# A change to a kernel

A Trainium2 kernel in raw Bass. Each change is traced through the code before it is run; then its result is given, and at the end why.

## The inputs

From the reference program:

~~~python
D_MODEL = 1024
BATCH = 1
SEQ = 512
DEPTH = 2
N_MIXERS = 2
PLE_DIM = 256
CONV_DIM = D_MODEL
CONV_WIDTH = 31
HEAD_DIM = 64
HEADS_PER_GROUP = 8
DILATION_GROUPS = ((128, 1), (512, 4), (2048, 16))
N_GROUPS = len(DILATION_GROUPS)
QKV_DIM = N_GROUPS * HEADS_PER_GROUP * HEAD_DIM
ATTN_OUT_DIM = HEADS_PER_GROUP * HEAD_DIM
BLOCK = 128
ROPE_THETA = 500000.0
ROT_DIM = HEAD_DIM // 4
EPS = 1e-6
NEG_INF = -1e30
N_CONV_LAYERS = (DEPTH + 1) // 2
N_ATTN_LAYERS = DEPTH // 2
OUT_SCALE = (2.0 * DEPTH) ** -0.5
PLE_SCALE = 0.5
DEPTH_2 = 1
CHUNK = 64
ATT_HEADS = 8
ATT_KV_HEADS = 2
ATT_HEAD_DIM = 64
IDX_HEADS = 8
IDX_HEAD_DIM = 64
TOPK_MAX = 256
Q_BLOCK = 128
MLSTM_HEADS = 4
MLSTM_QK_DIM = 64
MLSTM_V_DIM = 128
CONV_WIDTH_2 = 4
MIX_A = ATT_HEADS * ATT_HEAD_DIM
MIX_B = MLSTM_HEADS * MLSTM_V_DIM
D_FF = 2816
D_IN = sum(SPLIT_WIDTHS)
_drawn_inputs = setup_inputs
def setup_inputs(seed=0):
    out = dict(first_inputs(seed))
    for name, value in second_inputs(seed + 1).items():
        if name != "x":
            out[name + "_2"] = value
    return out
def setup_inputs(seed=0):
    import zlib
    import numpy as np
    out = dict(_drawn_inputs(seed))
    spreads = {}
    factors = {'norm_g': 7.191,
     'conv_dw_b': 5.406,
     'conv_ln_g': 8.0,
     'conv_ln_b': 8.0,
     'attn_q_norm': 8.0,
     'attn_k_norm': 8.0,
     'ple_norm_g': 33.731,
     'ffn1_norm_2': 5.276,
     'mix_norm_2': 3.849,
     'q_norm_2': 94.389,
     'k_norm_2': 92.637,
     'idx_k_norm_2': 112.232,
     'conv_b_2': 28.871,
     'b_i_2': 200.0,
     'b_f_2': 39.472,
     'm_head_norm_2': 64.0,
     'ffn2_norm_2': 23.702}
    for name, (base, spread) in spreads.items():
        noise = np.random.default_rng([zlib.crc32(name.encode()), seed]).standard_normal(out[name].shape)
        drawn = base * np.exp(spread * noise) if base else spread * noise
        out[name] = __import__('jax').numpy.asarray(drawn.astype(out[name].dtype))
    for name, factor in factors.items():
        out[name] = (out[name] * factor).astype(out[name].dtype)
    return out
~~~

## The kernel

This version passes the check below. Parts that the changes do not touch are left out, as marked.

~~~python
from collections import defaultdict
from contextlib import ExitStack, contextmanager
import numpy as np
import concourse.bass as bass
from concourse import mybir
P = 128
S = 512
D = 1024
KC = D // P
RING = 4
AHEAD = 3
EPS = 1e-6
# ... lines 13 to 43 left out
READS = (8, 8, 8, 8, 40, 4, 8, FF, 8, 28, 16, 4, 8, FF, 8)
TILES = (25, 4, 8, 8, 40, 4, 8, 2 * FF, 24, 28, 16, 4, 8, 2 * FF, 24)
TILES0 = [sum(TILES[:n]) for n in range(15)]
READ0 = [4 + sum(READS[:n]) for n in range(15)]
# ... lines 48 to 71 left out
    def up(self, sem, by=1):
# ... lines 73 to 76 left out
        before = dict(self.n)
# ... lines 78 to 90 left out
V_TILES = (7, 8, 9)
SUM_SLOT = {t + 1: n for n, t in enumerate(QK_TILES)}
V_SLOT = {t + 1: g for g, t in enumerate(V_TILES)}
# ... lines 94 to 115 left out
def build(nc, weights, x_in, ple_in, pos_in, params_in, consts_in, masks_in, out, spill):
    ctx = ExitStack()
    with ctx:
# ... lines 119 to 198 left out
        read_out = sem("read_out")
# ... lines 200 to 270 left out
        def begin(k, stage):
            k.n[tile_done], k.n[read_out] = TILES0[stage], READ0[stage]
# ... lines 273 to 276 left out
                if v and s not in (tile_done, read_out, "prep", "tile") and s not in landed + lo_landed:
# ... lines 278 to 357 left out
        def _(sp):
# ... lines 359 to 374 left out
            for m in range(KC):
                sp.wait_ge(read_out, READ0[LAST] + m + 1)
# ... lines 377 to 379 left out
        def _(pool):
# ... lines 381 to 412 left out
            for c in range(4):
                for j in range(SLOTS):
                    if j in QK_TILES:
# ... lines 416 to 418 left out
                        pool.wait_ge(read_out, READ0[4] + SLOTS * c + j + 1)
# ... lines 420 to 429 left out
        def _(act):
# ... lines 431 to 442 left out
                    act.wait_ge(tile_done, k.at("prep", 1 - RING))
# ... lines 444 to 448 left out
            def prep():
                prep_hi()
                prep_low()
            def prep_rates(tiles, **more):
                return {"prep": tiles, **{landed[s]: 4 * tiles for s in range(RING)}}
# ... lines 454 to 483 left out
            def new_x(m, n, hi, gain, made, order=None):
                act.wait_ge(made, k.up(made))
                if hi is not None:
                    for j in range(m, m + n):
                        dst, src = hi[:, j, :], X[:, j, :]
                        if order is not None:
                            dst, src = residues(dst), order(src)
                        act.activation(dst, src, ACT.Copy, scale=col(gain, j)).then_inc(split_hi, 1)
# ... lines 492 to 502 left out
            def ple(hi, gain, order=None):
# ... lines 504 to 506 left out
                for u in range(KC):
# ... lines 508 to 513 left out
                    new_x(u, 1, hi, gain, x_new, order)
            def adds_to_x(parts, hi, gain, squared=True, between=None, keep=False):
                for u in range(KC):
# ... lines 517 to 520 left out
                    if squared:
                        new_x(u, 1, hi, gain, read_out)
# ... lines 523 to 582 left out
                                   scale=col("taps", 32 * c + CONV_W - 1 - t)).then_inc(taps_begun, 1)
                copy(cv_yh[:, c % 2, PAD:PAD + S], cv_a[:, c % 2, :])
                act.activation(cv_yl[:, c % 2, PAD:PAD + S].bitcast(F32R), cv_a[:, c % 2, :], ACT.Copy, scale=-1.0)\
                    .then_inc(y_hi, 1)
                k.up(y_hi)
                prep()
                if c < KC - 1:
                    make_diag(c)
                prep()
                if c < KC - 1:
                    conv_gate(c + 1)
                    prep()
                if c in PLE_AT:
                    m = PLE_AT.index(c)
                    act.wait_ge(ple_loaded, 32)
                    copy(pl_hi[:, m, :], pl_raw[:, m, :])
                    act.activation(pl_lo[:, m, :].bitcast(F32R), pl_raw[:, m, :], ACT.Copy, scale=-1.0)\
                        .then_inc(ple_hi, 1)
                act.wait_ge(tile_done, CONV_DONE["g", c])
                act.activation(cv_G[:, c, :], ps[:, 4, :], ACT.Silu).then_inc(gate_out, 1)
                k.up(gate_out)
            prep()
            prep()
            k.up(y_done, KC)
            stage_end(act, "act", k, 0)
            begin(k, 1)
            def projected(t):
                act.wait_ge(tile_done, k.up(tile_done))
                for q in range(2):
                    at = 4 * (t % 2) + 2 * q
                    src = ps[:, 4 * (t == 2) + 2 * q:4 * (t == 2) + 2 * q + 2, :]
                    dst = pl_P0[:, at:at + 2, :] if t < 2 else (pl_half, pl_raw)[t - 2][:, 2 * q:2 * q + 2, :]
                    copy(dst, src).then_inc(read_out, 1)
                    k.up(read_out)
                if t >= 2:
                    act.wait_ge(read_out, k.at(read_out))
                    act.dma_start(spill[:, 4 * (t - 2):4 * (t - 2) + 4, :], (pl_half, pl_raw)[t - 2][:, :, :])\
                        .then_inc(spilled, 16)
            k.up(pe_out)
            logs()
            act.wait_ge(y_done, k.at(y_done))
            projected(0)
            for c in range(KC):
                act.wait_ge(n_done, k.up(n_done))
                square(cv_Y[:, c, :])
                if c == 3:
                    prep()
            guess(7, 1.0 / D, sq_used, KC)
            for c in range(KC + 1):
                if c < KC:
                    act.wait_ge(tmp_done, k.up(tmp_done))
                    act.activation(sq[:, c % 2, :], tmp[:, c % 2, :], ACT.Silu, bias=col("ln_b", c))\
                        .then_inc(act_out, 1)
                    k.up(act_out)
                if c:
                    split(H_hi[:, c - 1, :], src=cv_Y[:, c - 1, :])
                if c == 1:
                    projected(1)
# ... lines 641 to 647 stand in the diff
            begin(k, 2)
            def angles(u):
                if u == KC - 1:
                    act.wait_ge(angles_done, 2)
# ... lines 652 to 658 stand in the diff
            ple(H_hi, "norm_g1", by_residue)
            stage_end(act, "act", k, 3)
            begin(k, 4)
            act.wait_ge(spilled, 32)
            act.dma_start(at_mask[:, :, :], masks_in).then_inc(mask_loaded, 16)
            k.up(dve_out)
            normed = k.n[n_done]
            def exps(a, n):
                for u in pair_units(n):
                    act.wait_ge(m_done, UNITS * a + u + 1)
                    st, probs = at_st[:, u % 4, :], unit_home(a, u)
                    act.activation(probs, probs, ACT.Exp, bias=st[:, 1:2], accum_out=st[:, 2:3]).then_inc(e_done, 1)
            def turned_out(a, n):
                used = UNITS * a + 2 * n - 2 * (a == 3 and n > 0)
                if used:
                    act.wait_ge(o_done, used)
                for u in pair_units(n):
                    act.wait_ge(t_done, UNITS * a + u + 1)
                    turned = ps[:, turned_bank(u), :]
                    bands = turned[:, 0:2 * (P + HALF_BAND)].rearrange("p (h x) -> p h x", h=2)[:, :, 0:P]
                    home = turned_home(a, u)
                    copy(home[:, 0:NQ * HEAD].rearrange("p (b h q) -> p h b q", h=2, q=QB),
                         bands.rearrange("p h (b q) -> p h b q", q=QB))
                    copy(home[:, NQ * HEAD:PT_COLUMNS], turned[:, WINDOW:S]).then_inc(pt_done, 1)
            def values_out(pair, v):
                act.wait_ge(v_turned, GROUPS * pair + v + 1)
                copy(at_V[:, 3 * (pair % 2) + v, :], ps[:, 1, :]).then_inc(v_copied, 1)
            for c in range(4):
                a = c - 1
                for j in range(SLOTS):
                    if c == 0 and j == 0:
                        prep()
                        logs()
                        guess(4, 1.0 / D)
                    if j - 1 in SUM_SLOT:
                        k.up(sq_used)
                        guess_var()
                    if j == 9:
                        values_out(c, 0)
                        exps(c, 0)
                    if a >= 0:
                        if j < 2:
                            values_out(a, 1 + j)
                        if j in (0, 2, 4, 6):
                            turned_out(a, j // 2)
                        if j in (1, 3, 5):
                            exps(a, (j + 1) // 2)
                        if j == 8:
                            split(at_Yh[:, a, :], 0)
                    if c or j:
                        prep()
                    k.up(tile_done)
                    k.up(read_out)
                    if j == GATE_TILE:
                        act.wait_ge(read_out, k.at(read_out))
                        act.activation(at_SG[:, c % 2, :], at_SG[:, c % 2, :], ACT.Silu).then_inc(gated, 1)
                        k.up(gated)
                        logs()
                    elif j in V_TILES:
                        pass
                    else:
                        if j == 0 and c:
                            act.wait_ge(read_out, k.at(read_out, -1))
                        act.wait_ge(tile_done, k.at(tile_done))
                        raw = at_raw[:, 6 * (c % 2) + QK_TILES.index(j), :]
                        copy(raw, ps[:, slot_bank(j), :]).then_inc(read_out, 1)
                        act.wait_ge(read_out, k.at(read_out))
                        square(raw)
            values_out(3, 1)
            turned_out(3, 0)
            exps(3, 1)
            values_out(3, 2)
# ... lines 731 to 736 stand in the diff
            attention_over(k, unit=(m_done, e_done, t_done, pt_done, o_done), chunk=(n_done,))
            stage_end(act, "act", k, 4)
            begin(k, 5)
# ... lines 740 to 746 stand in the diff
            stage_end(act, "act", k, 6)
            begin(k, 7)
            ffn_up()
            stage_end(act, "act", k, 7)
            begin(k, 8)
            act.wait_ge(restored, 16)
            adds_to_x(3, H_hi, "mix", keep=True)
            stage_end(act, "act", k, 8)
            begin(k, 9)
            prep()
            logs()
            guess(4, 1.0 / D)
            prep()
            for c in range(KC):
                split(N_hi[:, c, :], c % 2)
                if c == 3:
                    prep()
            prep()
            k.up(tile_done, RAW_TILES)
            k.up(read_out, RAW_TILES)
            def exps(u):
                n = P * (SPARSE_UNITS[u][2] + 1)
                act.wait_ge(m_done, k.up(m_done))
                act.activation(ds_P[:, u % 2, 0:n], ds_P[:, u % 2, 0:n], ACT.Exp, bias=ds_st[:, u, 1:2],
                               accum_out=ds_st[:, u, 2:3]).then_inc(e_done, 1)
                k.up(e_done)
            for t in range(13):
                if t == 2:
                    act.wait_ge(small_turned, 1)
                    act.activation(IW[:, :, 0:8], ps[:, 4, :].rearrange("p (b r) -> p b r", r=P)[:, :, 0:8],
                                   ACT.Copy, scale=(HEAD ** -0.5) * (8 ** -0.5)).then_inc(small_copied, 1)
                if t == 2:
                    act.wait_ge(conv_done, t - 1)
                    act.activation(ml_U[:, t - 2, :], ml_h[:, :], ACT.Silu).then_inc(xc_done, 1)
                if t == 6:
                    act.wait_ge(gates_in, 1)
                    logs()
                    link(act.activation(ml_m[0:MH, :], ml_g[:, 1, :], ACT.Abs))
                    link(act.activation(ml_m[0:MH, :], ml_m[0:MH, :], ACT.Exp, scale=-1.0))
                    act.activation(ml_m[0:MH, :], ml_m[0:MH, :], ACT.Ln, bias=1.0).then_inc(logs_done, 1)
                if t == IDX_TILE + 2:
                    guess(4, 1.0 / HEAD, sq_used)
                if t == 10:
                    act.wait_ge(small_turned, 2)
                    copy(ml_cT[:, :, 0:4], ps[:, 4, 0:16].rearrange("p (b h) -> p b h", h=4)).then_inc(small_copied, 1)
                if t == 12:
                    act.wait_ge(v_turned, V0 + 1)
                    copy(ml_U[:, 4, :], ps[:, 5, :]).then_inc(v_copied, 1)
                if t > RAW_TILES:
                    prep()
                if t >= 10:
                    n = P * (t - 8)
                    for h in range(8):
                        act.wait_ge(pe_out, k.up(pe_out))
                        if h >= 2 or t > 10:
                            act.wait_ge(dve_out, k.up(dve_out))
                        act.activation(ds_P[:, h % 2, 0:n], ps[:, 6 + h % 2, 0:n], ACT.Relu).then_inc(act_out, 1)
# ... lines 804 to 915 left out
            begin(k, 11)
            for m in range(4):
                act.activation(gate_a(2 * m, 2), gate_a(2 * m, 2), ACT.Sigmoid).then_inc(gated, 1)
                k.up(gated)
            for m in range(4):
                prep()
                act.wait_ge(tmp_done, k.up(tmp_done))
                copy(m_hi[:, 2 * m:2 * m + 2, :], mb[:, 2 * m:2 * m + 2, :]).then_inc(split_hi, 1)
                k.up(split_hi)
                if m == 1:
                    act.dma_start(X[:, 4:8, :], spill[:, 4:8, :]).then_inc(x_back, 16)
            stage_end(act, "act", k, 11)
            begin(k, 12)
            adds_to_x(1, H_hi, "ffn2")
            stage_end(act, "act", k, 12)
            begin(k, 13)
            ffn_up()
            stage_end(act, "act", k, 13)
            begin(k, 14)
            adds_to_x(3, None, None, squared=False)
            stage_end(act, "act", k, 14)
        @block.vector
        def _(dve):
            k = Counts()
            k.up(x_summed)
            def link(instr):
                instr.then_inc(dve_chain, 1)
                dve.wait_ge(dve_chain, k.up(dve_chain))
            def prep():
                k.up("prep")
            def prep_rates(tiles):
                return {"prep": tiles}
            def newton(bank, scale, to, made=None, times=1):
                k.up(x_totalled if made is None else made, times)
                dve.wait_ge(ln_done, k.up(ln_done))
                link(dve.tensor_scalar(var[:, :], ps[:, bank, :], scale, EPS, ALU.mult, ALU.add))
                dve.wait_ge(r0_done, k.up(r0_done))
                refine(to)
            def refine(to):
                link(dve.tensor_tensor(to[:, :], r0[:, :], r0[:, :], ALU.mult))
                link(dve.scalar_tensor_tensor(to[:, :], to[:, :], -0.5, var[:, :], ALU.mult, ALU.mult))
                dve.scalar_tensor_tensor(to[:, :], to[:, :], 1.5, r0[:, :], ALU.add, ALU.mult).then_inc(rs_done, 1)
                dve.wait_ge(rs_done, k.up(rs_done))
            def head_var(bank):
                dve.wait_ge(sq_used, k.up(sq_used))
                dve.scalar_tensor_tensor(var[:, :], ps[:, bank, :], 1.0 / HEAD, ex[:, :], ALU.mult, ALU.add)\
                    .then_inc(var_done, 1)
                dve.wait_ge(var_done, k.up(var_done))
            def head_newton():
                dve.wait_ge(r0_done, k.up(r0_done))
                refine(rs)
            def sum_x(n=1):
                dve.wait_ge(x_squared, k.up(x_squared))
                for j in range(n):
                    src = r0[:, :] if n == 1 else sq[:, j, :]
                    instr = dve.tensor_tensor(var[:, :], var[:, :], src, ALU.add)
                    if j < n - 1:
# ... lines 973 to 979 stand in the diff
                        dst, src, high = lo[:, j, :], X[:, j, :], hi[:, j, :].bitcast(F32)
                        if order is not None:
                            dst, src, high = residues(dst), order(src), residues(high)
# ... lines 983 to 989 stand in the diff
                dve.wait_ge(made, k.up(made))
            def split(dst, src, hi):
                dve.wait_ge(split_hi, k.up(split_hi))
                dve.tensor_tensor(dst, src, hi.bitcast(F32), ALU.subtract).then_inc(split_lo, 1)
                k.up(split_lo)
            def normed(gain, hi=H_hi, lo=H_lo, between=()):
                for c in range(KC + 1):
                    if c < KC:
                        if c >= 2:
                            dve.wait_ge(split_lo, k.at(split_lo))
                        dve.scalar_tensor_tensor(tmp[:, c % 2, :], X[:, c, :], col(gain, c), rx[:, :], ALU.mult,
                                                 ALU.mult).then_inc(tmp_done, 1)
                        k.up(tmp_done)
                    if c:
                        split(lo[:, c - 1, :], tmp[:, (c - 1) % 2, :], hi[:, c - 1, :])
                    if c in between:
                        between[c]()
            def ple(pl_P, hi, lo, gain, order=None):
                prep()
                newton(4, 1.0 / D, rx)
                link(dve.memset(var[:, :], 0.0))
                for u in range(KC):
                    if u:
                        prep()
                    v = u % 2
                    dve.wait_ge(tile_done, k.up(tile_done))
                    dve.tensor_tensor(tmp[:, v, :], ps[:, bank_of(k.n["prep"] - AHEAD - 1), :], rx[:, :], ALU.mult)\
# ... lines 1017 to 1026 stand in the diff
                    link(dve.memset(var[:, :], 0.0))
                def aside(u):
                    for _ in range(parts):
                        prep()
                    if u and squared:
                        split_x(u - 1, 1, hi, lo, gain)
                    if between is not None:
                        between(u)
                for u in range(KC):
                    bank = bank_of(k.n["prep"] - AHEAD) if parts == 1 else u % 4
                    if u < len(moved):
                        bank += moved[u]
                    first = parts == 1 and u < KC - 1
                    if not first:
                        aside(u)
                    dve.wait_ge(tile_done, k.up(tile_done, parts))
                    add_x(u, 1, ps[:, bank:bank + 1, :], scale, read_out)
                    if first:
                        aside(u)
                if squared:
                    split_x(KC - 1, 1, hi, lo, gain)
            def ffn_up():
                newton(4, 1.0 / D, rx)
                with k.repeat(dve, FF // 2, {scaled: 2, read_out: 2, tmp_done: 2, gated: 2, split_hi: 2, split_lo: 2,
                                             tile_done: 4, **prep_rates(4)}) as i:
                    for j in range(2):
                        prep()
                        dve.wait_ge(tile_done, k.up(tile_done))
                        dve.tensor_tensor(sq[:, j, :], ps[:, bank_of(k.n["prep"] - AHEAD - 1), :], rx[:, :],
                                          ALU.mult).then_inc(scaled, 1)
                        k.up(scaled)
                        prep()
                        dve.wait_ge(tile_done, k.up(tile_done))
                        dve.tensor_tensor(tmp[:, j, :], ps[:, bank_of(k.n["prep"] - AHEAD - 1), :], rx[:, :],
                                          ALU.mult).then_inc(read_out, 1)
                        dve.wait_ge(read_out, k.up(read_out))
                        dve.wait_ge(gated, k.up(gated))
                        dve.tensor_tensor(tmp[:, j, :], sq[:, j, :], tmp[:, j, :], ALU.mult).then_inc(tmp_done, 1)
                        k.up(tmp_done)
                        split(chunk(mid_lo, 2 * i + j), tmp[:, j:j + 1, :], chunk(mid_hi, 2 * i + j))
            for _ in range(4):
                dve.drain().then_inc(read_out, 1)
            dve.drain().then_inc(x_summed, 1)
            begin(k, 0)
            for y in (cv_yh, cv_yl):
                dve.memset(y[:, :, 0:PAD].bitcast(F32), 0.0)
            dve.memset(ones, 1.0).then_inc(ones_made, 1)
            for q, t in ((0, cv_a), (1, cv_acc)):
                dve.wait_ge(x_loaded[q], 16)
                x = X[:, 2 * q:2 * q + 2, :]
                link(dve.tensor_tensor(t[:, :, :], x, x, ALU.mult))
                dve.tensor_tensor(t[:, 0, :], t[:, 0, :], t[:, 1, :], ALU.add).then_inc(first_summed, 1)
            prep()
            prep()
            dve.wait_ge(par_loaded, 16)
            newton(7, 1.0 / D, rx, first_totalled)
            normed("norm_g0")
            prep()
# ... lines 1085 to 1111 left out
                        dve.wait_ge(taps_begun, 2 * c + n + 1)
                        continue
                    w = col("taps", 32 * c + CONV_W - 1 - t)
                    acc = running_sums(c)[:, n % 2, t:S]
                    if n > 3:
                        dve.wait_ge(dve_chain, k.at(dve_chain, -1))
                    dve.scalar_tensor_tensor(acc, a[:, 0:S - t], w, acc, ALU.mult, ALU.add).then_inc(dve_chain, 1)
                    k.up(dve_chain)
            add_sums(KC - 1)
            add_diag(KC - 1)
            for _ in range(TILES[0] + AHEAD - 1 - k.n["prep"]):
                prep()
            k.up(gate_out, KC)
            stage_end(dve, "dve", k, 0)
            begin(k, 1)
            dve.wait_ge(pe_out, k.up(pe_out))
            for c in range(KC):
                dve.scalar_tensor_tensor(cv_Y[:, c, :], ps[:, 6, :], -1.0 / D, cv_Y[:, c, :], ALU.mult, ALU.add)\
                    .then_inc(n_done, 1)
                k.up(n_done)
                if c in (3, 6):
                    prep()
            prep()
            newton(7, 1.0 / D, rs, sq_used, KC)
            for c in range(KC + 2):
                if c < KC:
                    dve.scalar_tensor_tensor(tmp[:, c % 2, :], cv_Y[:, c, :], col("ln_g", c), rs[:, :], ALU.mult,
                                             ALU.mult).then_inc(tmp_done, 1)
                    k.up(tmp_done)
                if 0 <= c - 1 < KC:
                    dve.wait_ge(act_out, k.up(act_out))
                    dve.tensor_tensor(cv_Y[:, c - 1, :], sq[:, (c - 1) % 2, :], cv_G[:, c - 1, :], ALU.mult)\
                        .then_inc(tmp_done, 1)
                    k.up(tmp_done)
                if c >= 2:
                    split(H_lo[:, c - 2, :], cv_Y[:, c - 2, :], H_hi[:, c - 2, :])
                if c == 3:
                    prep()
            k.up(read_out, 8)
            stage_end(dve, "dve", k, 1)
            begin(k, 2)
            def angles(u):
                ang, n, part = rp[:, 1, :], rp[:, 2, :], rp[:, 3, :]
                if u == 1:
                    dve.wait_ge(pos_loaded, 16)
                    link(dve.tensor_copy(residues(part), by_residue(rp[:, 0, :].bitcast(I32))))
                    link(dve.tensor_scalar(ang, part, col("inv_freq"), None, ALU.mult))
                if u in (2, 4):
                    dst, turn = ((at_C[:, :], 0.0), (rp[:, 4, :], 0.25))[u == 4]
                    link(dve.tensor_scalar(n, ang, 1.0 / (2 * np.pi), turn, ALU.mult, ALU.add))
                    link(dve.tensor_scalar(n, n, ROUND, None, ALU.add))
                    link(dve.tensor_scalar(n, n, ROUND, None, ALU.subtract))
                    link(dve.scalar_tensor_tensor(dst, n, -TURN[0], ang, ALU.mult, ALU.add))
                if u in (3, 5):
                    dst, shift = ((at_C[:, :], 0.0), (rp[:, 4, :], float(np.pi / 2)))[u == 5]
                    link(dve.tensor_scalar(dst, dst, shift, None, ALU.add))
                    for turn_part in TURN[1:]:
                        link(dve.scalar_tensor_tensor(dst, n, -turn_part, dst, ALU.mult, ALU.add))
                    dve.tensor_scalar(dst, dst, PI, -PI, ALU.min, ALU.max).then_inc(angles_done, 1)
            prep()
            adds_to_x(1, 1.0, G_hi, G_lo, "ple_g0", between=angles, moved=(4, 4))
            stage_end(dve, "dve", k, 2)
            begin(k, 3)
            ple(pl_P0, H_hi, H_lo, "norm_g1", by_residue)
            stage_end(dve, "dve", k, 3)
            begin(k, 4)
            dve.wait_ge(spilled, 32)
            dve.wait_ge(angles_used, 2)
            dve.memset(at_pair[:, :, :], 0.0)
            for j in range(2):
                link(dve.tensor_tensor(at_st[:, 0, j:j + 1], col(("q_pair", "k_pair")[j]), col("turn"), ALU.mult))
            dve.tensor_scalar(at_T[:, 0, :], at_C[:, :], col("k_norm"), None, ALU.mult)
            dve.tensor_scalar(at_T[:, 1, :], at_S[:, :], at_st[:, 0, 1:2], None, ALU.mult)
            link(dve.tensor_scalar(at_C[:, :], at_C[:, :], col("q_norm"), None, ALU.mult))
            link(dve.tensor_scalar(at_S[:, :], at_S[:, :], at_st[:, 0, 0:1], None, ALU.mult))
            dve.drain().then_inc(dve_out, 1)
            k.up(dve_out)
            def gate(a):
                dve.wait_ge(o_done, UNITS * (a + 1))
                dve.wait_ge(gated, silus + a + 1)
                dve.tensor_tensor(by_residue(tmp[:, 0, :]), residues(ps[:, 6, :]), residues(at_SG[:, a % 2, :]),
                                  ALU.mult)\
                    .then_inc(tmp_done, 1)
                k.up(tmp_done)
                split(at_Yl[:, a, :], tmp[:, 0, :], at_Yh[:, a, :])
            def masked_pair(a, n):
                if a == 0 and n == 0:
                    dve.wait_ge(mask_loaded, 16)
                dve.wait_ge(s_done, PAIRS * a + n + 1)
                for u in pair_units(n):
                    st = at_st[:, u % 4, :]
                    link(dve.tensor_tensor_reduce(
                        out=unit_home(a, u), in0=ps[:, score_bank(a, u), :], in1=at_mask[:, unit_rows(u)[1], :],
                        scale=HEAD ** -0.5, scalar=TAKEN, op0=ALU.add, op1=ALU.max, accum_out=st[:, 0:1]))
                    dve.tensor_scalar(st[:, 1:2], st[:, 0:1], -1.0, None, ALU.mult).then_inc(m_done, 1)
            def normal_pair(a, n):
                for u in pair_units(n):
                    st, probs = at_st[:, u % 4, :], unit_home(a, u)
                    dve.wait_ge(e_done, UNITS * a + u + 1)
                    link(dve.reciprocal(st[:, 3:4], st[:, 2:3]))
                    dve.tensor_scalar(probs, probs, st[:, 3:4], None, ALU.mult).then_inc(p_done, 1)
            silus = k.n[gated]
            k.up(gated, 4)
            for c in range(4):
                a = c - 1
                for j in range(SLOTS):
                    pair = (c, 0) if j == 9 else (a, (j + 1) // 2) if a >= 0 and j in (1, 3, 5) else None
                    if j - 1 in SUM_SLOT:
                        head_var(1)
                    if pair is not None:
                        masked_pair(*pair)
                    prep()
                    if c == 0 and j == 0:
                        newton(4, 1.0 / D, rx)
                        link(dve.tensor_scalar(ex[:, :], var[:, :], EPS, None, ALU.mult))
                    if j - 1 in SUM_SLOT:
                        head_newton()
                    if pair is not None:
                        normal_pair(*pair)
                    if j - 1 in SUM_SLOT:
# ... lines 1232 to 1265 left out
            for m in range(4):
                if m == 3:
                    split_x(4, 2, G_hi, G_lo, "ple_g1")
# ... lines 1269 to 1272 left out
                if m:
                    split_x(6 if m == 3 else 2 * m - 2, 2, G_hi, G_lo, "ple_g1")
# ... lines 1275 to 1389 left out
            for s_ in range(15):
# ... lines 1391 to 1424 left out
                if s_ - 1 in HEAD_SUMS:
                    kind, m = HEAD_SUMS[s_ - 1]
                    head_newton()
                    if kind == "c":
                        src, gain = dsa_chunk(m)
                        dve.scalar_tensor_tensor(src, src, col(gain), rs[:, :], ALU.mult, ALU.mult)\
# ... lines 1431 to 1506 left out
        def _(pe):
# ... lines 1508 to 1528 left out
            def two_tiles(banks, hi, lo, arriving, order, first_done=None):
# ... lines 1530 to 1532 left out
                for which, b in order:
# ... lines 1534 to 1538 left out
                    for q, (w, x) in enumerate(((wh, hi), (wh, lo), (wl, hi))):
# ... lines 1540 to 1573 left out
            def blocks(hi, lo, n=KC, at=0, first=0):
                return [(first + b, hi[:, at + b, :], lo[:, at + b, :]) for b in range(n)]
            def single(hi, lo, arriving=None, least=0, between=None):
                pe.wait_ge(read_out, max(least, k.at(read_out, -3)))
                tile([(bank_of(k.n["tile"]), True, True, blocks(hi, lo))], arriving, between=between)
                k.up(read_out)
            def pair(hi, lo, arriving=None):
                pe.wait_ge(read_out, k.at(read_out, -1))
                for n in range(2):
                    tile([(bank_of(k.n["tile"]), True, True, blocks(hi, lo))], None if n else arriving)
# ... lines 1584 to 1598 left out
            def ple(hi, lo, late, filling, least=(0,) * KC):
                pe.wait_ge(read_out, max(least[1], k.at(read_out, -2)))
                two_tiles([bank_of(k.n["tile"] + n) for n in range(2)], hi, lo, arrivals(), held_back(late, filling), norm)
                k.up(read_out, 2)
                for u in range(2, KC):
                    single(hi, lo, None, least[u])
# ... lines 1605 to 1615 left out
            def up():
# ... lines 1617 to 1623 left out
                with k.repeat(pe, FF // 2 - 1, {"tile": 4, read_out: 2, **{lo: 16 for lo in lo_landed}}):
# ... lines 1625 to 1645 left out
            for c in range(KC):
                if c + 1 < KC:
                    a = 2 * ((c + 1) % 2)
                    if c:
                        pe.wait_ge(read_out, READ0[0] + c)
# ... lines 1651 to 1680 left out
            project(0, 0, READ0[1])
# ... lines 1682 to 1694 left out
            project(1, 0, READ0[1] + 2)
            pe.wait_ge(rs_done, k.at(rs_done))
            project(2, 4, READ0[1])
            project(3, 0, READ0[1] + 4)
            stage_end(pe, "pe", k, 1)
            begin(k, 2)
            pe.wait_ge(read_out, READ0[1] + 6)
            two_tiles((4, 5), H_hi, H_lo, arrivals(), by_turns())
            k.up(read_out, 2)
            for u in range(2, KC):
                single(H_hi, H_lo, None, READ0[2] if u < 6 else 0)
# ... lines 1706 to 1745 left out
                mm.then_inc(s_done, 1)
            def two_values(a, first):
                if first == 0:
                    pe.wait_ge(v_copied, GROUPS * (a + 1))
                    if a:
                        pe.wait_ge(split_lo, gated_out + a)
                pe.wait_ge(pt_done, UNITS * a + first + 2)
                r = unit_rows(first)[1]
                for b in (4, 5, 0, 1, 2, 3):
                    for u in (first, first + 1):
                        rows = unit_rows(u)[0]
                        g, v = (0, b) if b < 4 else (b - 3, r)
                        q0, q1 = BAND[b]
                        mm = pe.matmul(ps[rows, 6, r * P + q0:r * P + q1],
                                       at_V[:, 3 * (a % 2) + g, v * P + rows.start:v * P + rows.stop],
                                       turned_home(a, u)[:, BAND_AT[b]:BAND_AT[b] + q1 - q0], start=b == 4, stop=b == 3,
                                       skip_group_check=True)
                        if b == 3:
                            mm.then_inc(o_done, 1)
            def turn_probs(a, u):
                pe.wait_ge(p_done, UNITS * a + u + 1)
                probs = unit_home(a, u)
                for n, b in enumerate((1, 0, 2, 3)):
                    mm = pe.transpose(ps[:, turned_bank(u), n * P:(n + 1) * P], probs[:, b * P:(b + 1) * P], ident)
                mm.then_inc(t_done, 1)
            def turn_pair(a, n):
                if UNITS * a + 2 * n:
                    pe.wait_ge(pt_done, UNITS * a + 2 * n)
                for u in pair_units(n):
                    turn_probs(a, u)
            def turn_values(c, g):
                pe.wait_ge(read_out, k.at(read_out, 0 if (c, g) == (3, 2) else -1))
                if g == 0:
                    pe.wait_ge(var_done, len(QK_TILES) * (c + 1))
                else:
                    pe.wait_ge(v_copied, GROUPS * c + g)
                for b in range(NQ):
                    v = value_rows(c, g)
                    mm = pe.transpose(ps[:, 1, b * P:(b + 1) * P], v[:, b * P:(b + 1) * P], ident)
                mm.then_inc(v_turned, 1)
            def first_projection(n, pairs):
                s = (k.n["tile"] + n // 2) % RING
                for b in pairs:
                    at = (4 * (n % 2) + b) * P
                    wh, wl = w_hi[:, s, at:at + P], w_lo[:, s, at:at + P].bitcast(F32R)
                    for q, (w, x) in enumerate(((wh, at_Yh), (wh, at_Yl), (wl, at_Yh))):
                        mm = pe.matmul(ps[:, n, :], w, x[:, b, :], start=b == 0 and q == 0, stop=b == 3 and q == 2,
                                       skip_group_check=True)
                return mm
            for c in range(4):
                a = c - 1
                for j in range(SLOTS):
                    first = c == 0 and j == 0
                    pe.wait_ge(read_out, k.at(read_out, -1))
                    tile([(slot_bank(j), True, True, blocks(H_hi, H_lo))], arrivals() if first else None)
                    k.up(read_out)
                    if first:
                        pe.wait_ge(x_summed, k.at(x_summed))
# ... lines 1804 to 1809 stand in the diff
                        if c == 3:
                            pair_scores(3, 1)
                        turn_pair(c, 0)
                    if a >= 0:
                        if j in (0, 2, 4):
                            pair_scores(a, 1 + j // 2)
                        if j in (1, 3, 5):
                            two_values(a, j - 1)
                            turn_pair(a, (j + 1) // 2)
                        if j == 6:
# ... lines 1820 to 1827 stand in the diff
                            pe.wait_ge(var_done, n)
                        if j == 1 and c:
                            pe.wait_ge(v_copied, GROUPS * c)
                        sum_squares(0, 1, 1, head_ones)
            pe.wait_ge(read_out, k.at(read_out, -1))
            for n in range(2):
                s = (k.n["tile"] + n) % RING
                pe.wait_ge(lo_landed[s], k.n[lo_landed[s]] + 16)
            first_projection(0, range(3))
            turn_values(3, 2)
            pair_scores(3, 2)
            two_values(3, 0)
            turn_pair(3, 1)
            pair_scores(3, 3)
            first_projection(1, range(3))
            turn_pair(3, 2)
            two_values(3, 2)
            turn_pair(3, 3)
            two_values(3, 4)
            two_values(3, 6)
            attention_over(k, unit=(m_done, p_done, t_done, pt_done, o_done), pair=(s_done,), chunk=(r0_done, rs_done, n_done, var_done))
            k.up(split_lo, 4)
            stage_end(pe, "pe", k, 4)
            begin(k, 5)
            for n in (2, 3):
                first_projection(n, range(3))
            pe.wait_ge(split_lo, k.at(split_lo))
            for n in range(4):
                mm = first_projection(n, (3,))
                if n % 2:
                    mm.then_inc(tile_done, 1)
            for _ in range(2):
                k.up(lo_landed[k.n["tile"] % RING], 16)
                k.up("tile")
                k.up(read_out)
            for m in range(2, 4):
                pe.wait_ge(read_out, k.at(read_out, -1))
                tile([(2 * (m % 2) + n, True, True, blocks(at_Yh, at_Yl, n=4, first=4 * n)) for n in range(2)])
                k.up(read_out)
            squared(4)
            k.up(split_lo, KC)
            stage_end(pe, "pe", k, 5)
            begin(k, 6)
            ple(G_hi, G_lo, 4, 4, [READ0[6] - 1] * 2 + [READ0[6]] * 2 + [0] * 4)
            stage_end(pe, "pe", k, 6)
            begin(k, 7)
            up()
            stage_end(pe, "pe", k, 7)
            begin(k, 8)
            down(READ0[8], bank_of(TILES0[8] - 2))
            squared()
            k.up(split_lo, KC)
            stage_end(pe, "pe", k, 8)
            begin(k, 9)
            def turn_values(h, bank):
                pe.wait_ge(read_out, k.at(read_out, -1))
                if h:
                    pe.wait_ge(v_copied, V0 + h)
                for b in range(NQ):
                    mm = pe.transpose(ps[:, bank, b * P:(b + 1) * P], ml_U[:, 4 + h, b * P:(b + 1) * P], ident)
                mm.then_inc(v_turned, 1)
# ... lines 1889 to 1905 left out
            for t in range(13):
                if t == RAW_TILES:
                    k.up(split_lo, KC)
                if t < RAW_TILES:
                    single(H_hi, H_lo, None if t else arrivals(), READ0[9] - 3 + bank_of(k.n["tile"]))
                elif t == RAW_TILES:
                    pe.wait_ge(read_out, max(READ0[9] - 3 + bank_of(k.n["tile"]), k.at(read_out, -2)))
# ... lines 1913 to 1944 left out
                if t >= 11:
                    turn_values(t - 11, 5)
# ... lines 1947 to 1957 left out
            for s_ in range(15):
# ... lines 1959 to 1966 left out
                if s_ < 2:
                    turn_values(2 + s_, 7)
# ... lines 1969 to 2066 left out
            pe.wait_ge(read_out, max(READ0[12] - 1, k.at(read_out, -2)))
            two_tiles([bank_of(k.n["tile"] + n) for n in range(2)], m_hi, m_lo, arrivals(2), held_back(2, 4))
            k.up(read_out, 2)
            for u in range(2, KC):
                single(m_hi, m_lo, None, READ0[12] - 1 if u < 4 else 0)
# ... lines 2072 to 2078 left out
            down(READ0[14], bank_of(TILES0[14] - 2))
# ... lines 2080 to 2209 left out
    which, key_res, key_l = (v.reshape(1, 1, WINDOW) for v in np.meshgrid(np.arange(2), np.arange(4), np.arange(QB), indexing="ij"))
# ... lines 2211 to 2223 left out
~~~

## The check

Each version is built for the chip and then run in the instruction-level simulator with its race detector on. The run must end, and the outputs must be finite and agree with the reference within bounds. A version can fail by a data race, a semaphore race, a deadlock, NaN or inf, wrong values, a read of memory that it has not written, or a refusal by the build. The simulator fills memory that was never written with NaN and refuses most reads of bytes that still belong to an earlier tile.

## Change 1, to the kernel above

~~~diff
--- before.py
+++ after.py
@@ -641,7 +641,9 @@
                     prep()
                 if c == 4:
                     projected(2)
-                if c == 7:
+                if c == 5:
+                    prep()
+                if c == KC:
                     projected(3)
                     act.dma_start(rp[:, 0, :].bitcast(I32), pos_in.to_broadcast([P, S])).then_inc(pos_loaded, 16)
             stage_end(act, "act", k, 1)
@@ -652,7 +654,6 @@
                     act.activation(at_S[:, :], at_C[:, :], ACT.Sin).then_inc(angles_used, 1)
                     act.wait_ge(angles_used, 1)
                     act.activation(at_C[:, :], rp[:, 4, :], ACT.Sin).then_inc(angles_used, 1)
-            prep()
             adds_to_x(1, G_hi, "ple_g0", between=angles)
             stage_end(act, "act", k, 2)
             begin(k, 3)
@@ -731,6 +732,7 @@
             exps(3, 2)
             turned_out(3, 1)
             exps(3, 3)
+            prep()
             turned_out(3, 2)
             turned_out(3, 3)
             split(at_Yh[:, 3, :], 0)
@@ -740,7 +742,8 @@
             act.dma_start(pl_P1[:, :, :], spill).then_inc(restored, 16)
             for m in range(4):
                 new_x(2 * m, 2, G_hi, "ple_g1", read_out)
-                prep()
+                if m < 3:
+                    prep()
             stage_end(act, "act", k, 5)
             begin(k, 6)
             ple(H_hi, "ffn1")
@@ -973,7 +976,7 @@
                         link(instr)
                 instr.then_inc(x_summed, 1)
                 dve.wait_ge(x_summed, k.up(x_summed))
-            def split_x(m, n, hi, lo, gain, order=None):
+            def split_x(m, n, hi, lo, gain, order=None, summed=True):
                 if hi is not None:
                     for j in range(m, m + n):
                         dve.wait_ge(split_hi, k.up(split_hi))
@@ -983,7 +986,8 @@
                         dve.scalar_tensor_tensor(dst, src, col(gain, j), high, ALU.mult, ALU.subtract)\
                             .then_inc(split_lo, 1)
                         k.up(split_lo)
-                sum_x(n)
+                if summed:
+                    sum_x(n)
             def add_x(m, n, src, scale, made):
                 dve.scalar_tensor_tensor(X[:, m:m + n, :], src, scale, X[:, m:m + n, :], ALU.mult, ALU.add)\
                     .then_inc(made, 1)
@@ -1017,10 +1021,11 @@
                         .then_inc(read_out, 1)
                     k.up(read_out)
                     if u:
-                        split_x(u - 1, 1, hi, lo, gain, order)
+                        split_x(u - 1, 1, hi, lo, gain, order, summed=u < KC - 1)
                     dve.wait_ge(gated, k.up(gated))
                     link(dve.tensor_tensor(tmp[:, v, :], sq[:, v, :], pl_P[:, u, :], ALU.mult))
                     add_x(u, 1, tmp[:, v:v + 1, :], 1.0, x_new)
+                sum_x()
                 split_x(KC - 1, 1, hi, lo, gain, order)
             def adds_to_x(parts, scale, hi, lo, gain, squared=True, between=None, moved=()):
                 if squared:
@@ -1804,6 +1809,8 @@
                         pe.matmul(residues(ps[:, 4, :]), ones, by_residue(var[:, :]), start=True, stop=True)\
                             .then_inc(x_totalled, 1)
                         k.up(x_totalled)
+                    if j in V_SLOT:
+                        turn_values(c, V_SLOT[j])
                     if j == 8:
                         pair_scores(c, 0)
                     if j == 9:
@@ -1820,8 +1827,6 @@
                             two_values(a, 2 * PAIRS - 2)
                         if j == 0:
                             turn_values(a, 2)
-                    if j in V_SLOT:
-                        turn_values(c, V_SLOT[j])
                     if j in SUM_SLOT:
                         n = len(QK_TILES) * c + SUM_SLOT[j]
                         if n:
~~~

### Trace

1. Hunks in order.
- Act stage 1: a prep at c == 5; `projected(3)` and the `rp` position DMA move from c == 7 to c == KC.
- Act stage 2: the opening prep goes.
- Act stage 4: a prep before `turned_out(3, 2)`.
- Act stage 5: the prep after m == 3 goes.
- DVE: `split_x` gains `summed`. In `ple`, the sum of chunk 6 runs after `add_x(7)` (`var`, `r0`, `x_squared`, `x_summed`).
- PE stage 4: `turn_values(c, V_SLOT[j])` (bank 1, `v_turned`) runs ahead of the j == 8 and j == 9 work.

2. Prep moved to stage 1. The DVE count gives TILES0[2] + 3 = 32 once this prep is counted. If Act keeps the same count, its tile is index 31, and `act.wait_ge(tile_done, k.at("prep", 1 - RING))` asks for 28. Tiles 25 to 28 are the projections, so 28 means project(2) is done. `projected(2)` at c == 4 already waited for that. One tile further ahead would need project(3), and PE gives that after READ0[1] + 4, met by `projected(1)`. No hang arises. The printed check skips "prep", so the stage bookkeeping does not refuse the move.

3. Preps in stages 4 and 5. TILES0[5] = 85. Act enters this point at 88, so the moved prep is index 88 and asks for tile_done 85, which is the last stage 4 tile. PE issues that tile at c = 3, j = 9, before any pair that Act still owes. In stage 5 the preps 89, 90 and 91 ask for 86, 87 and 88. Each follows a `new_x` on a `read_out` whose tile is that one. Index 91 follows m == 2, whose tile is index 87, so 88 is reached. Apart from these preps, nothing between old and new place reads Act's prep count in the printed lines.

4. DVE `ple`. At u = 7: `split_x(6, summed=False)`, wait gated, `add_x(7)`, `sum_x()` for 6, then `split_x(7)` with its sum. Could Act overwrite `r0` before sum 6? Its square body is among lines left out, but `x_summed` counts keep their order and total. Could they wait on each other? x_squared for 6 comes from Act's `new_x(6)`, which needs `add_x(6)` and, of the sums, only sum 5, both made at u = 6. Act's part for chunk 7 can give `split_hi` before it squares. The sums reach `var` in the same order, each behind `dve.wait_ge(x_summed, ...)`. The values are unchanged.

5. PE `turn_values`. V_SLOT = {8: 0, 9: 1, 10: 2}, and only 8 and 9 occur. At j = 8, `k.at(read_out, -1)` covers tile 7, evacuated by DVE, and `var_done` 6(c+1) covers the last sum read of bank 1, done at DVE slot 7. Neither needs `pair_scores(c, 0)`. At j = 9, g = 1 waits for v_copied 3c + 1. Act gives it in `values_out(c, 0)`, its first work at slot 9, needing only v_turned from PE j = 8. Exps and `turn_pair(c, 0)` come after on both sides. No cycle is visible. The bodies of `pair_scores` and `score_bank` are left out.

6. `projected(3)`. It reads banks 0 to 3 in two copies (q = 0: banks 0, 1; q = 1: banks 2, 3), each `.then_inc(read_out, 1)`. With R = READ0[1], the first three projections bring `read_out` to R + 6, and these bring it to R + 8 = READ0[2]. Who else increments `read_out` near here? DVE stage 2: `add_x(u, 1, ps[...], scale, read_out)`, after tile_done for tile 29.

7. What held that DVE increment behind the two copies before? PE stage 2 waits only for R + 6, then `two_tiles((4, 5), H_hi, H_lo, ...)`. Tile 29 cannot finish without H_hi chunk 7. In the old code Act ran `projected(3)` at c = 7, and `split(H_hi[:, 7, :], ...)` at c = 8. The copies were thus in front of the split that releases tile 29.

8. In the new code, at c = 8 the body runs `if c: split(H_hi[:, c - 1, :], ...)` first, then `if c == KC: projected(3)`. The split of chunk 7 is in front of the copies. DVE then makes H_lo chunk 7, PE finishes tile 29 in bank 4, and DVE may run `add_x(0)` and raise `read_out`. Nothing printed puts that after either copy: banks 4 and 5 needed only R + 6, and weight tiles 29 to 31 are already prepared.

9. Does DVE's own wait close it? After `add_x(0)` it waits for READ0[2] + 1 = R + 9, which needs both copies. This stops a second DVE increment, but the first is already out. The possible set is then six old increments, one DVE increment, and copy q = 0: total R + 8.

10. Which waits ask for R + 8? First, inside `projected(3)`: `act.wait_ge(read_out, k.at(read_out))` is R + 8, guarding `act.dma_start(spill[:, 4:8, :], pl_raw)`. It can pass on DVE's increment while copy q = 1 is still writing `pl_raw[:, 2:4, :]`. Second, PE's `single(H_hi, H_lo, None, READ0[2] ...)` for u = 2 waits for max(R + 8, R + 7) = R + 8. It can then write one of banks 0 to 3 while copy q = 1 reads banks 2 and 3. Both waits can be met by differing increments.

11. How close is it in time? The copies start right after the split. Tile 29 still needs the DVE subtraction, the last matmuls and the add. The values may therefore come out right, yet no dependency orders the increments. Any barrier inside `stage_end` is left out, but PE's waits of R + 6 and READ0[2] show the stages overlap.

12. Weighing. The preps, deferred sum and early turns close. The fault is the swapped order of `split` of chunk 7 and `projected(3)`, which leaves the R + 8 waits on `read_out` satisfiable by DVE's increment. The race detector should report a semaphore race; a data race on `pl_raw` or a PSUM bank is its consequence. A pass would rest on an unseen ordering.

Verdict before the run: it fails with a semaphore race (chance of passing: 22 in 100).

### Result

The version failed with a semaphore race.

~~~text
SemaphoreRace: DVE (I-3945) increments semaphore 125:read_out from 20 to 21 and is not ordered after Activation (I-1268)'s wait for it >= 20, which can be met by Activation (I-1265) (incremented it to 19), Activation (I-1266) (incremented it to 20) and also by Activation (I-1265) (incremented it to 19) and this update: on hardware the wait may pass after either.
~~~

## Trying a fix

Steps 8 to 10 found this fault. `READ0[1]` is 12, so Activation's wait for 20 is `projected(3)`'s R + 8. I-1265 and I-1266 are its two copies, and DVE's increment is `add_x(0)`. Moving `projected(3)` behind the split of chunk 7 set it off.

~~~diff
--- before.py
+++ after.py
@@ -644,5 +644,5 @@
                 if c == 5:
                     prep()
-                if c == KC:
+                if c == KC - 1:
                     projected(3)
                     act.dma_start(rp[:, 0, :].bitcast(I32), pos_in.to_broadcast([P, S])).then_inc(pos_loaded, 16)
~~~

At `KC - 1`, both copies and the wait for 20 again precede the split of chunk 7, on which tile 29 and `add_x(0)` depend. This also covers PE's wait for 20. The moved preps, deferred sum and early `turn_values` remain. Deferring the sum resembles `adds_to_x`, where `add_x(u)` already precedes the sum of chunk u - 1. The remaining risk is a second fault in stage 4, where `pair_scores` is left out. Chance of passing: 84 in 100.

The patched version passed the check.

The pass confirms that both copies now count before DVE's first stage 2 increment; no chip ran it. It cures the fault but gives up the later place of `projected(3)`: `KC` is 8, so `KC - 1` is the passing kernel's c == 7, and this part of the change is taken back. Ahead of the split at c == KC would give the same order (not run). The forecast's parallel is too wide: `first = parts == 1 and u < KC - 1` leaves `add_x(7)` behind the sum of chunk 6. The hunks kept were not tested alone.

## Why change 1 failed

The message applies this rule: a wait for at least a count is unsafe when an increment that it did not count can meet it in place of a counted one and is ordered neither after the wait nor after the increments that it counted.

In the passing kernel the copies and the wait stood ahead of the split of H_hi chunk 7 on one engine, and that split releases the first stage 2 tile.

A chip could be harmed when timing falls so (not run): by the code, the `spill` DMA may read `pl_raw[:, 2:4, :]` before the second copy has written it. PE's wait for `READ0[2]` can pass early too, and the Trainium skill's page on PSUM calls a TensorE write meeting a ScalarE read on one bank and quadrant an error.

The trace in hindsight. Steps 8 to 10 decided it, and the recount agrees with them: READ0[2] + 1 = 21, and PE's `k.at(read_out, -3)` is 22 - 3 = 19 = R + 7. Step 4 rests on Act's left-out squaring lines. Step 10's bank for PE's tile at u = 2 rests on the left-out `bank_of`. Step 5's "done at DVE slot 7" rests on the unprinted `QK_TILES`, and its closing on the unprinted `pair_scores`. Steps 2 and 3 assume Act's prep count. The message settles step 11's doubt: no unseen barrier orders the pair. PE's wait at u = 2, the second place named in step 10, is covered by the same edit. The patched version keeps the moved preps, the deferred sum and the early `turn_values`, and passes the check with them.

To carry over. When increments of a shared semaphore are moved behind work that releases another engine's next increment of it, recount every wait on that semaphore with the other engine's increment taken first, unless that increment is ordered after the wait or after the increments that the wait counts.
